# A change to a kernel

A Trainium2 kernel in Tile for eight cores. Each change is traced through the code before it is run; then its result is given, and at the end why.

## The inputs

From the reference program:

~~~python
D_MODEL = 1024
BATCH = 1
SEQ = 512
DEPTH = 2
CHUNK = 64
N_MIXERS = 2
N_SB_LAYERS = (DEPTH + 1) // 2
N_TM_LAYERS = DEPTH // 2
SB_HEADS = 16
SB_HEAD_DIM = D_MODEL // SB_HEADS
SB_QBLOCK = 128
TM_CHUNK = 128
TM_GROUPS = 8
TM_GROUP_DIM = D_MODEL // TM_GROUPS
D_FF = -(-8 * D_MODEL // (3 * 256)) * 256
EPS = 1e-6
kernel_name = "hybrid_stickbreak_tokenmlp_swiglu"
_drawn_inputs = setup_float32
def setup_float32(seed: int = 0) -> dict:
    key = jax.random.key(0)
    ks = jax.random.split(key, 24)
    D = D_MODEL
    def nrm(k, shape, s):
        return jax.random.normal(k, shape, jnp.float32) * s
    return {
        "x": nrm(ks[0], (BATCH, SEQ, D), 1.0),
        "c": nrm(ks[1], (BATCH, D), 1.0),
        "mix_ada_w": nrm(ks[2], (DEPTH, D, 3 * D), 0.5 * D ** -0.5),
        "mix_ada_b": nrm(ks[3], (DEPTH, 3 * D), 0.02),
        "mix_pre_g": 1.0 + nrm(ks[4], (DEPTH, D), 0.02),
        "mix_post_g": 1.0 + nrm(ks[5], (DEPTH, D), 0.02),
        "sb_w_qkv": nrm(ks[6], (N_SB_LAYERS, D, 3 * D), D ** -0.5),
        "sb_w_o": nrm(ks[7], (N_SB_LAYERS, D, D), D ** -0.5),
        "tm_w_in": nrm(ks[8], (N_TM_LAYERS, D, 2 * D), D ** -0.5),
        "tm_ln_g": 1.0 + nrm(ks[9], (N_TM_LAYERS, D), 0.02),
        "tm_w_s": nrm(ks[10], (N_TM_LAYERS, TM_GROUPS, TM_CHUNK, TM_CHUNK), TM_CHUNK ** -0.5),
        "tm_b_s": 1.0 + nrm(ks[11], (N_TM_LAYERS, TM_GROUPS, TM_CHUNK), 0.02),
        "tm_w_out": nrm(ks[12], (N_TM_LAYERS, D, D), D ** -0.5),
        "ffn_ada_w": nrm(ks[13], (DEPTH, D, 3 * D), 0.5 * D ** -0.5),
        "ffn_ada_b": nrm(ks[14], (DEPTH, 3 * D), 0.02),
        "ffn_pre_g": 1.0 + nrm(ks[15], (DEPTH, D), 0.02),
        "ffn_post_g": 1.0 + nrm(ks[16], (DEPTH, D), 0.02),
        "ffn_w_gate": nrm(ks[17], (DEPTH, D, D_FF), D ** -0.5),
        "ffn_w_up": nrm(ks[18], (DEPTH, D, D_FF), D ** -0.5),
        "ffn_w_down": nrm(ks[19], (DEPTH, D_FF, D), D_FF ** -0.5),
    }
def setup_float32(seed=0):
    import zlib
    import numpy as np
    out = dict(_drawn_inputs(seed))
    spreads = {}
    factors = {'mix_pre_g': 5.84,
     'mix_post_g': 6.536,
     'tm_ln_g': 59.49,
     'tm_b_s': 52.241,
     'ffn_pre_g': 5.039,
     'ffn_post_g': 22.288}
    for name, (base, spread) in spreads.items():
        noise = np.random.default_rng([zlib.crc32(name.encode()), seed]).standard_normal(out[name].shape)
        drawn = base * np.exp(spread * noise) if base else spread * noise
        out[name] = __import__('jax').numpy.asarray(drawn.astype(out[name].dtype))
    for name, factor in factors.items():
        out[name] = (out[name] * factor).astype(out[name].dtype)
    return out
def setup_inputs():
    return {k: jnp.asarray(v).astype(jnp.bfloat16) for k, v in setup_float32(0).items()}
~~~

## The kernel

This version passes the check below.

~~~python
import concourse.bass as bass
from concourse import mybir
AF = mybir.ActivationFunctionType
ALU = mybir.AluOpType
AX = mybir.AxisListType
BF = mybir.dt.bfloat16
F32 = mybir.dt.float32
F32R = mybir.dt.float32r
F16 = mybir.dt.float16
ET = mybir.EngineType
C8 = ("core_a", "core_b", "hbm")
GROUPS = [list(range(8))]
EPS = 1e-6
D = 1024
FF = 352
FILL = 0.6
BULK = 3.0
WINDOW = 0.1
LATE = 1.0
PRIO = {"ada": 0.0, "x": 0.0, "fold_v": 0.0, "v0": 0.0, "v1": 0.0, "zeros": 0.0, "vectors": 0.1, "later": 0.4, "later2": 0.4, "mix": 0.4, "att0": 0.0, "att1": 0.1, "loads": 0.5,
        "PG1": 1.0, "GN2": 0.0, "PG2": 1.0, "GN3": 1.0, "PG3": 2.0}
BULKS = [[3.0] * 4 for _ in range(4)]
STAGE = [[0.0, 0.0, 0.0, 0.0], [0.5, 0.5, 0.5, 0.5], [1.0, 1.0, 1.0, 1.0], [1.5, 1.5, 1.5, 1.5]]
HD = BF
FT = [(0, 128), (128, 128), (256, 96)]
HOP = {"PE": 0.25, "ACT": 0.22, "DVE": 0.18, "POOL": 0.1, "SP": 0.0}
def input_shard_spec():
    return {
        "mix_ada_w": (None, None, C8),
        "ffn_ada_w": (None, None, C8),
        "mix_ada_b": (None, C8),
        "ffn_ada_b": (None, C8),
        "sb_w_o": (None, C8, None),
        "tm_w_out": (None, C8, None),
        "ffn_w_gate": (None, None, C8),
        "ffn_w_up": (None, None, C8),
        "ffn_w_down": (None, C8, None),
        "tm_w_s": (None, C8, None, None),
        "tm_b_s": (None, C8, None),
        "tm_ln_g": (None, C8),
    }
class Weaver:
    def __init__(self):
        self.free = {"PE": 3.1, "ACT": 0.0, "DVE": 0.0, "POOL": 0.0, "SP": 0.0, "DMA": 0.0}
        self.ev = {}
        self.prio = dict(PRIO)
        self.bulk = {}
        self.sent = 0.0
        self.live = []
        self.table = None
        self.slots = []
    def level(self, c, stage):
        self.prio[f"c{c}"] = STAGE[c][stage]
        self.bulk[f"c{c}"] = BULKS[c][stage]
    def put(self, slots, t):
        for s in slots:
            s.t = t
            self.slots.append(s)
    def _find(self, n):
        self.slots.sort(key=lambda s: s.t)
        return self.slots[:n] if len(self.slots) >= n else None
    def _take(self, got):
        self.slots = self.slots[len(got):]
        return got
    def spawn(self, gen, name):
        self._step([gen, None, name], None)
    def _step(self, th, value):
        try:
            th[1] = th[0].send(value)
        except StopIteration:
            if th in self.live:
                self.live.remove(th)
            return
        if th not in self.live:
            self.live.append(th)
    def dma(self, t, dur):
        start = max(self.free["DMA"], t)
        self.free["DMA"] = start + dur
        return start + dur
    def _start(self, req):
        t = 0.0
        for w in req[2]:
            if isinstance(w, str):
                if w not in self.ev:
                    return None
                w = self.ev[w]
            t = max(t, w)
        if len(req) > 4:
            f = self._find(req[4])
            if f is None:
                return None
            t = max([t] + [s.t for s in f])
        return t
    def _switch(self, req, name):
        late = LATE if req[0] == "ACT" and len(req) > 3 and req[3] and req[3] != self.table else 0.0
        return late + (self.bulk.get(name, BULK) if len(req) > 3 and req[3] == "bulk" else 0.0)
    def run(self):
        while self.live:
            can = []
            for th in self.live:
                r = self._start(th[1])
                if r is None:
                    continue
                req = th[1]
                if isinstance(req[1], tuple):
                    own = HOP["DVE"] if req[0][0] == "+" else 0.0
                    at = {"DVE": r - own, "ACT": r}
                    e, d = min(zip(req[0].strip("+").split("/"), req[1]),
                               key=lambda a: max(at[a[0]], self.free[a[0]]) + a[1] + HOP[a[0]])
                    r = at[e]
                    req = (e, d) + tuple(req[2:])
                can.append((max(r, self.free[req[0]]), r + self.prio[th[2]] + self._switch(req, th[2]), th, req))
            assert can, "streams wait for each other"
            first = min(c[0] for c in can)
            s, _, th, req = min((c for c in can if c[0] <= first + WINDOW), key=lambda c: c[1])
            two = isinstance(th[1][1], tuple)
            if req[0] == "ACT" and len(req) > 3 and req[3] and req[3] != self.table:
                s = max(s, self.free["ACT"] + 1.3)
            if req[0] == "PE":
                self.idle(s - self.free["PE"])
            self.free[req[0]] = s + req[1]
            if req[0] == "ACT" and len(req) > 3 and req[3]:
                self.table = req[3]
            t = s + req[1] + HOP[req[0]]
            if len(req) > 4:
                t = (t, self._take(self._find(req[4])))
            self._step(th, (t, req[0]) if two else t)
class Slot:
    def __init__(self, tile_):
        self.t = 0.0
        self.f = tile_[:]
        self.b = tile_[:].bitcast(BF)
        self.h = tile_[:].bitcast(F16)
    def x(self, dt):
        return self.h if dt == F16 else self.b
def kernel(tc, ins, outs):
    nc = tc.nc
    out = outs[0]
    W = Weaver()
    with (
        tc.sbuf_pool(name="const", bufs=1) as cp,
        tc.psum_pool(name="ps", bufs=1) as pp,
        nc.allow_low_precision(reason="the sums of squares are rounded once, to the array's fp32r"),
    ):
        W.slots = [Slot(pp.tile([128, 512], F32, name=f"bank{i}")) for i in range(7)]
        warm = pp.tile([128, 512], F32, name="warm")
        made = {}
        def T(name, shape, dt):
            if name not in made:
                made[name] = cp.tile(shape, dt, name=name)
            return made[name]
        pid = nc.sync.partition_id()
        rowa = cp.tile([32, 128], BF, name="rowa")
        nc.vector.memset(rowa[:], 0.0)
        rows = cp.tile([96, 128], BF, name="rows")
        nc.vector.memset(rows[:], 0.0)
        def move(eng, dst, src):
            if eng == "ACT":
                nc.scalar.copy(dst, src)
            else:
                nc.vector.tensor_copy(dst, src)
        def vec_rows(eng, tile_, r0, ap, n):
            eng.dma_start(out=tile_[r0:r0 + n, :], in_=ap.rearrange("l (k f) -> (l k) f", f=128))
        vec_rows(nc.scalar, rowa, 0, ins["c"], 8)
        vec_rows(nc.scalar, rowa, 8, ins["mix_ada_b"], 6)
        vec_rows(nc.scalar, rowa, 16, ins["mix_pre_g"], 16)
        x64 = cp.tile([64, D], BF, name="x64")
        xv = ins["x"][0].rearrange("(tt s i) d -> tt s i d", tt=4, s=8)
        for tt in range(4):
            nc.sync.dma_start(out=x64[16 * tt:16 * tt + 16, :], in_=xv[tt, bass.ds(pid, 1)][0])
        ADA = [("mix_ada_w", 0), ("ffn_ada_w", 0), ("mix_ada_w", 1), ("ffn_ada_w", 1)]
        PRE = [16, 32, 24, 40]
        POST = [16, 48, 24, 56]
        SYNC = mybir.DependencyInfo(mybir.DependencyClass.Sync, mybir.DependencyReason.DATA)
        loads, lend = [], []
        def load(dst, src, us, after=None, t=0.0):
            d = nc.sync.dma_start(out=dst, in_=src)
            if after is not None:
                tc.add_manual_dep(d.ins, after.ins.name, SYNC, reason="load order")
            t = max(t, W.free["SP"])
            if len(loads) >= 7:
                w = 3 if len(loads) < 18 else 1
                tc.add_manual_dep(d.ins, loads[-w].ins.name, SYNC, reason="load window")
                t = max(t, lend[-w])
            W.free["SP"] = t + 0.45
            loads.append(d)
            lend.append(W.dma(t + 0.45, us) + 2.0)
            return lend[-1]
        def load_k(dst, src, us, **kw):
            v = src.rearrange("(k p) f -> p k f", p=128)
            load(dst[:, 0:4], v[:, 0:4], us, **kw)
            return load(dst[:, 4:8], v[:, 4:8], us)
        W.free["SP"] = 3.6
        wa = [cp.tile([128, 8, 384], BF, name=f"wa{a}") for a in range(4)]
        t_wa0 = load_k(wa[0][:], ins["mix_ada_w"][0], 1.2)
        wqkv = cp.tile([128, 8, 3, 128], BF, name="wqkv")
        qv = ins["sb_w_qkv"][0].rearrange("(k p) (n s f) -> n s p k f", p=128, n=3, s=8)
        for n in (1, 0):
            t_wqkv = load(wqkv[:, :, n, :], qv[n, bass.ds(pid, 1)][0], 1.46)
        identf = cp.tile([128, 128], F32, name="identf")
        nc.gpsimd.memset(identf[:], 0.0)
        nc.gpsimd.affine_select(out=identf[:], in_=identf[:], compare_op=ALU.not_equal, fill=1.0,
                                base=0, pattern=[[-1, 128]], channel_multiplier=1)
        ident16 = cp.tile([128, 128], F16, name="ident16")
        nc.vector.tensor_copy(ident16[:], identf[:])
        identr = cp.tile([128, 128], F32R, name="identr")
        nc.vector.tensor_copy(identr[:], identf[:])
        ident = cp.tile([128, 128], BF, name="ident")
        nc.vector.tensor_copy(ident[:], identf[:])
        mhalf = cp.tile([128, 1], F32, name="mhalf")
        nc.gpsimd.memset(mhalf[:], -0.5)
        tri = cp.tile([128, 128], F32, name="tri")
        nc.gpsimd.memset(tri[:], -1.0)
        negones = cp.tile([128, 128], F32R, name="negones")
        nc.vector.tensor_copy(negones[:], tri[:])
        nc.gpsimd.affine_select(out=tri[:], in_=tri[:], compare_op=ALU.is_ge, fill=0.0,
                                base=0, pattern=[[-1, 128]], channel_multiplier=1)
        uneg = cp.tile([128, 128], F32R, name="uneg")
        nc.vector.tensor_copy(uneg[:], tri[:])
        negm = cp.tile([128, 128], BF, name="negm")
        nc.gpsimd.memset(negm[:], -1e30)
        nc.gpsimd.affine_select(out=negm[:], in_=negm[:], compare_op=ALU.is_ge, fill=0.0,
                                base=0, pattern=[[-1, 128]], channel_multiplier=1)
        vec_rows(nc.gpsimd, rows, 16, ins["mix_post_g"], 16)
        vec_rows(nc.gpsimd, rows, 32, ins["ffn_pre_g"], 16)
        vec_rows(nc.gpsimd, rows, 48, ins["ffn_post_g"], 16)
        vec_rows(nc.gpsimd, rows, 64, ins["ffn_ada_b"], 6)
        vec_rows(nc.gpsimd, rows, 70, ins["tm_ln_g"], 1)
        brow = cp.tile([1, 128], BF, name="brow")
        nc.gpsimd.dma_start(out=brow[:], in_=ins["tm_b_s"][0])
        s16 = cp.tile([128, 16], F32, name="s16")
        nc.vector.tensor_reduce(s16[:], identf[:].rearrange("p (r i) -> p i r", r=8), axis=AX.X, op=ALU.add)
        bsum = cp.tile([128, 8, 16], F32R, name="bsum")
        nc.vector.tensor_copy(bsum[:], s16[:].unsqueeze(1).to_broadcast([128, 8, 16]))
        ssel = cp.tile([128, 2, 32], BF, name="ssel")
        nc.vector.memset(ssel[:], 0.0)
        zsel = cp.tile([64, 4, 2, 32], BF, name="zsel")
        nc.vector.memset(zsel[:], 0.0)
        for j in range(2):
            nc.vector.tensor_copy(ssel[:, j, 16 * j:16 * j + 16], s16[:])
            nc.vector.tensor_copy(zsel[:, :, j, 16 * j:16 * j + 16],
                                  identf[0:64, 0:64].rearrange("p (t i) -> p t i", t=4))
        ones1 = cp.tile([1, 128], BF, name="ones1")
        nc.vector.memset(ones1[:], 1.0)
        m0r = cp.tile([128, 8, 3], F32, name="m0r")
        m1r = cp.tile([128, 8, 3], F32, name="m1r")
        m2r = cp.tile([128, 8, 6], F32, name="m2r")
        h0r = [cp.tile([128, 8, 8, 32], F16, name=f"h0r{h}") for h in range(2)]
        hr = [cp.tile([128, 8, 8, 16], BF, name=f"hr{c}") for c in range(4)]
        dr = [cp.tile([128, D], BF, name=f"dr{c}") for c in range(4)]
        sr = [cp.tile([128, 8, 6], F32, name=f"sr{c}") for c in range(4)]
        fr = [cp.tile([128, 8, 128], BF, name=f"fr{c}") for c in range(4)]
        shared = [m0r[:], m1r[:], m2r[:]] + [t[:] for t in h0r + hr + dr + sr + fr]
        wo = cp.tile([128, D], BF, name="wo")
        wgu = [cp.tile([128, 8, 2, FF], BF, name=f"wgu{l}") for l in range(2)]
        wd = [cp.tile([128, 3, D], BF, name=f"wd{l}") for l in range(2)]
        win = cp.tile([128, 8, 2, 128], BF, name="win")
        wsr = cp.tile([128, 128], BF, name="wsr")
        wout = cp.tile([128, D], BF, name="wout")
        with tc.collective(replica_groups=GROUPS, shared_outs=shared, sems=41) as cc:
            sems = iter(cc.sems)
            def send(dst, src, pat, us, kind="repeat", **kw):
                s = next(sems)
                inc = cc.remote_dma_broadcast_einops(dst, src, remote_sem=s, **{kind: pat}, **kw)
                cc.wait_inc(s, inc, acquire=[dst])
                W.sent = max(W.sent, W.free["POOL"] + 0.85) + us
                return W.sent + 0.35
            gA = cp.tile([128, 32], F32, name="gA")
            gT = cp.tile([128, 96], F32, name="gT")
            sc = cp.tile([128, 8, 2], BF, name="sc")
            ms = cp.tile([128, 12], F32, name="ms")
            xr = [cp.tile([128, 128], F32, name=f"xr{c}") for c in range(4)]
            GT = cp.tile([128, 8], F32, name="GT")
            shl = cp.tile([128, 8, 2], BF, name="shl")
            row = {(k, a): cp.tile([128, 128], F32, name=f"{k}{a}") for k in ("PG", "GN") for a in range(4)}
            shift = [None] * 4
            wq16 = cp.tile([128, 8, 3, 128], F16, name="wq16")
            bq = cp.tile([128, 2], F32, name="bq")
            bv = cp.tile([128, 1], F32, name="bv")
            wsT = cp.tile([128, 128], BF, name="wsT")
            bb = cp.tile([128, 128], F32, name="bb")
            qT = cp.tile([128, 512], F32R, name="qT")
            kT = [cp.tile([128, 512], F32R, name=f"kT{i}") for i in range(2)]
            jkt = cp.tile([128, 1], F32, name="jkt")
            vS = cp.tile([128, 4, 128], BF, name="vS")
            def ada_mv(a, t):
                t, sl = yield ("PE", 0.6, [t, "silu_c"], "bulk", 1)
                ps = sl[0].f[:, 0:6].rearrange("p (j e) -> p j e", e=2)
                for j in range(3):
                    for k in range(8):
                        nc.tensor.matmul(ps[:, j, :], wa[a][:, k, j * 128:(j + 1) * 128], sc[:, k, :],
                                         start=(k == 0), stop=(k == 7))
                t = yield ("DVE", 0.27, [t] if a % 2 == 0 else [t, "gT"])
                m3 = T(f"m3{a}", [128, 3], F32)
                b0 = 64 + 3 * (a // 2)
                bsrc = gA[:, 8 + 3 * (a // 2):11 + 3 * (a // 2)] if a % 2 == 0 else gT[:, b0:b0 + 3]
                nc.vector.tensor_tensor(m3[:], ps[:, :, 0], bsrc, ALU.add)
                nc.vector.tensor_tensor(ms[:, 3 * a:3 * a + 3], ps[:, :, 1], m3[:], ALU.add)
                W.put(sl, t)
                return t
            def ada_g(m24, t):
                t = yield ("DVE", 0.2, [t])
                nc.vector.scalar_tensor_tensor(GT[:], m24[:, 8:16], 1.0, gA[:, 16:24], ALU.add, ALU.mult)
                nc.vector.tensor_copy(shl[:, :, 0], m24[:, 0:8])
                t = yield ("DVE", 0.1, [])
                nc.vector.tensor_tensor(shl[:, :, 1], m24[:, 0:8], shl[:, :, 0], ALU.subtract)
                return t
            def ada_rows(a, kind, src, t):
                t = yield ("DVE", 0.34, [t, "gT"])
                pg = T(f"{kind}col{a}", [128, 8], F32)
                if kind == "PG":
                    nc.vector.tensor_tensor(pg[:], src, gT[:, POST[a]:POST[a] + 8], ALU.mult)
                else:
                    nc.vector.scalar_tensor_tensor(pg[:], src, 1.0, (gT if a % 2 else gA)[:, PRE[a]:PRE[a] + 8],
                                                   ALU.add, ALU.mult)
                bc = T(f"bc{kind}{a % 2}", [128, 8, 16], F32R)
                nc.vector.tensor_copy(bc[:], pg[:].unsqueeze(2).to_broadcast([128, 8, 16]))
                t, sl = yield ("PE", 0.1, [t], None, 1)
                ps = sl[0].f
                nc.tensor.matmul(ps[:, 0:128], bc[:].rearrange("p o i -> p (o i)"), identr[:], start=True, stop=True)
                t, e = yield ("DVE/ACT", (0.2, 0.17), [t])
                move(e, row[kind, a][:], ps[:, 0:128])
                W.put(sl, t)
                W.ev[f"{kind}{a}"] = t
            def bias_mv(cols, t):
                sl = None
                for c, (f, m) in enumerate(cols):
                    if sl is None:
                        t, sl = yield ("PE", 0.21, [t], None, 1)
                        ps = sl[0].f[:, 0:2 * len(cols)].rearrange("p (j e) -> p j e", e=2)
                    else:
                        t = yield ("PE", 0.21, [])
                    for k in range(8):
                        nc.tensor.matmul(ps[0:m, c, :], f(k), shl[:, k, :], start=(k == 0), stop=(k == 7))
                return sl, ps, t
            def bias_out(dst, sl, ps, t, groups):
                t = yield ("DVE", 0.1 * len(groups), [t])
                for c0, c1, m in groups:
                    nc.vector.tensor_reduce(dst[0:m, c0:c1], ps[0:m, c0:c1, :], axis=AX.X, op=ALU.add)
                W.put(sl, t)
                return t
            def start():
                jk = [T(f"jk{i}", [64, 512], BF) for i in range(2)]
                ss = T("ss0", [64, 2], F32)
                tA = yield ("ACT", 0.6, [5.6], "exp")
                nc.scalar.activation(jk[0][:], x64[:, 0:512], AF.Square, accum_out=ss[:, 0:1])
                yield ("DVE", 0.65, [5.6])
                nc.vector.scalar_tensor_tensor(jk[1][:], x64[:, 512:1024], 1.0, x64[:, 512:1024], ALU.mult, ALU.mult,
                                               accum_out=ss[:, 1:2])
                t = yield ("DVE", 0.14, [tA])
                v = T("v0", [64, 1], F32)
                nc.vector.tensor_scalar(v[:], ss[:, 0:1], ss[:, 1:2], 1.0 / D, ALU.add, ALU.mult)
                nc.vector.tensor_scalar(v[:], v[:], EPS, None, ALU.add)
                t = yield ("POOL", 0.5, [t])
                r = T("r0", [64, 1], F32)
                nc.gpsimd.tensor_tensor(r[:], v[:], mhalf[0:64], ALU.pow)
                t = yield ("DVE", 0.35, [t])
                xn = T("xn0", [64, D], F16)
                nc.vector.tensor_scalar(xn[:], x64[:], r[:], None, ALU.mult)
                t, sl = yield ("PE", 0.4, [t], None, 1)
                tp = sl[0].h[:, 0:512].rearrange("p (k t) -> p k t", k=8)
                for k in range(8):
                    nc.tensor.transpose(tp[:, k, :], xn[:, k * 128:(k + 1) * 128], ident16[0:64, 0:64])
                hs = T("hs0", [128, 2, 8, 32], F16)
                tA = yield ("DVE", 0.33, [t])
                nc.vector.tensor_copy(hs[:, 0], tp[:, :, 0:32])
                tB = yield ("ACT", 0.3, [t])
                nc.scalar.copy(hs[:, 1], tp[:, :, 32:64])
                W.put(sl, max(tA, tB))
                yield ("POOL", 0.15, [tA])
                W.ev["h0A"] = send(h0r[0][:].rearrange("p r k t -> p r (k t)"),
                                   hs[:, 0].rearrange("p k t -> p (k t)"), "R p f -> S p R f", 1.46)
                yield ("POOL", 0.15, [tB, "m0_sent"])
                W.ev["h0B"] = send(h0r[1][:].rearrange("p r k t -> p r (k t)"),
                                   hs[:, 1].rearrange("p k t -> p (k t)"), "R p f -> S p R f", 1.46)
                W.spawn(load_stream(), "loads")
            def start_ada():
                t, sl = yield ("PE", 0.1, [4.8], None, 1)
                rt = sl[0].b
                nc.tensor.transpose(rt[:, 0:32], rowa[:], ident[0:32, 0:32])
                t = yield ("DVE", 0.3, [t])
                nc.vector.tensor_copy(gA[:], rt[:, 0:32])
                W.put(sl, t)
                ex = cp.tile([128, 8], F32, name="ex")
                nc.vector.tensor_scalar(ex[:], gA[:, 0:8], -1.0, 80.0, ALU.mult, ALU.min)
                t = yield ("ACT", 0.1, [t], "exp")
                nc.scalar.activation(ex[:], ex[:], AF.Exp)
                t = yield ("DVE", 0.9, [t])
                nc.vector.tensor_scalar(ex[:], ex[:], 1.0, None, ALU.add)
                nc.vector.reciprocal(ex[:], ex[:])
                sf = cp.tile([128, 8], F32, name="sf")
                nc.vector.tensor_tensor(sf[:], ex[:], gA[:, 0:8], ALU.mult)
                nc.vector.tensor_copy(sc[:, :, 0], sf[:])
                nc.vector.tensor_tensor(sc[:, :, 1], sf[:], sc[:, :, 0], ALU.subtract)
                W.ev["silu_c"] = t
                t = yield from ada_mv(0, t_wa0)
                yield ("POOL", 0.15, [t])
                t = send(m0r[:], ms[:, 0:3], "R p f -> S p R f", 0.05)
                W.ev["m0_sent"] = t
                m24 = m0r[:].rearrange("p r j -> p (r j)")
                t = yield from ada_g(m24, t)
                W.spawn(fold_qkv(max(t, t_wqkv)), "ada")
                W.spawn(fold_v(t), "fold_v")
                W.spawn(bias_v(t), "fold_v")
                sl, ps, t = yield from bias_mv([((lambda k, n=n: wqkv[:, k, n, :]), 128) for n in range(2)], t)
                t = yield from bias_out(bq, sl, ps, t, [(0, 2, 128)])
                t = yield ("DVE", 0.1, [t])
                nc.vector.tensor_scalar(bq[:, 0:1], bq[:, 0:1], 0.125, None, ALU.mult)
                W.ev["bq"] = t
                yield from ada_rows(0, "PG", m24[:, 16:24], t)
            def fold_qkv(t):
                for k in range(8):
                    yield ("DVE", 0.18, [t])
                    nc.vector.tensor_scalar(wq16[:, k, 0:2].rearrange("p n f -> p (n f)"),
                                            wqkv[:, k, 0:2].rearrange("p n f -> p (n f)"), GT[:, k:k + 1], None,
                                            ALU.mult)
                W.ev["wq16"] = W.free["DVE"] - 0.7
            def fold_v(t):
                for k in range(8):
                    t1, e = yield ("DVE/ACT", (0.12, 0.22), [t, "wv"])
                    if e == "ACT":
                        nc.scalar.activation(wq16[:, k, 2], wqkv[:, k, 2], AF.Copy, scale=GT[:, k:k + 1])
                    else:
                        nc.vector.tensor_scalar(wq16[:, k, 2], wqkv[:, k, 2], GT[:, k:k + 1], None, ALU.mult)
                W.ev["wv16"] = t1
            def bias_v(t):
                yield ("PE", 0.0, [t, "wv"])
                sl, ps, t = yield from bias_mv([((lambda k: wqkv[:, k, 2, :]), 128)], t)
                W.ev["bv"] = yield from bias_out(bv, sl, ps, t, [(0, 1, 128)])
            def zeros():
                yield ("DVE", 0.7, [2.0])
                for i in range(2):
                    z = slice(64 - 64 * i, 128 - 64 * i)
                    nc.vector.tensor_scalar(kT[i][z, :], mhalf[z, 0:1].to_broadcast([64, 512]), 0.0, None, ALU.mult)
            def vectors():
                t, sl = yield ("PE", 0.1, [15.0], None, 1)
                rt = sl[0].b
                nc.tensor.transpose(rt[:, 0:96], rows[:], ident[0:96, 0:96])
                t = yield ("DVE", 0.2, [t])
                nc.vector.tensor_copy(gT[:], rt[:, 0:96])
                W.put(sl, t)
                W.ev["gT"] = t
                t, sl = yield ("PE", 0.64, [20.0], "bulk", 1)
                for c in range(4):
                    o = sl[0].f[:, 128 * c:128 * c + 128]
                    for j in range(2):
                        for q in range(4):
                            nc.tensor.matmul(o[32 * q:32 * q + 32, :], zsel[:, c, j, :],
                                             x64[:, (2 * q + j) * 128:(2 * q + j + 1) * 128],
                                             start=(j == 0), stop=(j == 1), skip_group_check=True)
                t = yield ("DVE", 0.8, [t])
                for c in range(4):
                    nc.vector.tensor_copy(xr[c][:], sl[0].f[:, 128 * c:128 * c + 128])
                W.put(sl, t)
            lt = {}
            def load_stream():
                yield ("SP", 0.0, [])
                trig = cc.last_trigger
                W.ev["wv"] = load(wqkv[:, :, 2, :], qv[2, bass.ds(pid, 1)][0], 1.46, after=trig, t=W.free["POOL"] + 1.0)
                W.ev["wa1"] = load_k(wa[1][:], ins[ADA[1][0]][ADA[1][1]], 1.2)
                load(wo[:], ins["sb_w_o"][0], 0.8)
                def ffn(l):
                    for n, nm in ((0, "ffn_w_gate"), (1, "ffn_w_up")):
                        v = ins[nm][l].rearrange("(k p) f -> p k f", p=128)
                        load(wgu[l][:, 0:4, n, :], v[:, 0:4], 1.1)
                        t = load(wgu[l][:, 4:8, n, :], v[:, 4:8], 1.1)
                    W.ev[f"wgu{l}"] = t
                    for f, (f0, fm) in enumerate(FT):
                        t = load(wd[l][0:fm, f, :], ins["ffn_w_down"][l, f0:f0 + fm, :], 0.8)
                    W.ev[f"wd{l}"] = t
                ffn(0)
                wv_ = ins["tm_w_in"][0].rearrange("(k p) (n s f) -> n s p k f", p=128, n=2, s=8)
                for n in range(2):
                    t = load(win[:, :, n, :], wv_[n, bass.ds(pid, 1)][0], 1.46)
                W.ev["win"] = t
                W.ev["wsr"] = load(wsr[:], ins["tm_w_s"][0, 0], 0.2)
                for a in (2, 3):
                    W.ev[f"wa{a}"] = load_k(wa[a][:], ins[ADA[a][0]][ADA[a][1]], 1.2)
                load(wout[:], ins["tm_w_out"][0], 0.8)
                ffn(1)
            def later():
                t = yield from ada_mv(1, "wa1")
                W.prio["later"] = PRIO["later2"]
                yield ("POOL", 0.15, [t])
                t = send(m1r[:], ms[:, 3:6], "R p f -> S p R f", 0.05)
                m24 = m1r[:].rearrange("p r j -> p (r j)")
                shift[1] = m24[:, 0:8]
                W.ev["sh1"] = t
                yield from ada_rows(1, "GN", m24[:, 8:16], t)
                W.spawn(ada_rows(1, "PG", m24[:, 16:24], t), "PG1")
                yield from ada_mv(2, "wa2")
                t = yield from ada_mv(3, "wa3")
                yield ("POOL", 0.15, [t])
                t = send(m2r[:], ms[:, 6:12], "R p f -> S p R f", 0.07)
                t = yield ("DVE", 0.15, [t])
                m2 = cp.tile([128, 2, 8, 3], F32, name="m2")
                nc.vector.tensor_copy(m2[:], m2r[:].rearrange("p r (a j) -> p a r j", a=2))
                for a in (2, 3):
                    mm = m2[:, a - 2].rearrange("p r j -> p (r j)")
                    shift[a] = mm[:, 0:8]
                    W.ev[f"sh{a}"] = t
                    W.spawn(ada_rows(a, "GN", mm[:, 8:16], t), f"GN{a}")
                    W.spawn(ada_rows(a, "PG", mm[:, 16:24], t), f"PG{a}")
                W.prio["later"] = PRIO["mix"]
                t, sl = yield ("PE", 0.1, ["wsr"], None, 1)
                ps = sl[0].b
                nc.tensor.transpose(ps[:, 0:128], wsr[:], ident[:])
                t = yield ("DVE", 0.3, [t])
                nc.vector.tensor_copy(wsT[:], ps[:, 0:128])
                nc.vector.memset(wsT[64:128, 0:64], 0.0)
                W.put(sl, t)
                t, sl = yield ("PE", 0.1, [], None, 1)
                ps = sl[0].f
                nc.tensor.matmul(ps[:, 0:128], ones1[:], brow[:], start=True, stop=True)
                t = yield ("DVE", 0.2, [t])
                nc.vector.tensor_copy(bb[:], ps[:, 0:128])
                W.ev["mix"] = t
                W.put(sl, t)
            BANKS = [[[(0, 0, 256, 0), (1, 128, 128, 256)]],
                     [[(0, 256, 256, 0), (1, 256, 256, 256)], [(2, 256, 256, 0), (3, 384, 128, 256)]]]
            def attention(h):
                hs = slice(h * 256, h * 256 + 256)
                t0 = f"h0{'AB'[h]}"
                mov = [h0r[h][:, :, k, :].rearrange("p r (t i) -> p t r i", t=2) for k in range(8)]
                tq, sq = [], {}
                for n in (1, 0):
                    for kk in (0, 4):
                        if n not in sq:
                            t, sq[n] = yield ("PE", 0.52, [t0, "wq16"], "bulk" if h else None, 1)
                        else:
                            t = yield ("PE", 0.52, [], "bulk" if h else None)
                        for k in range(kk, kk + 4):
                            nc.tensor.matmul(sq[n][0].f[:, 0:256], wq16[:, k, n, :], mov[k],
                                             start=(k == 0), stop=(k == 7))
                    tq.append(t)
                W.spawn(values(h, t0, mov), f"v{h}")
                tk = yield ("DVE", 0.78, [tq[0], "bq"])
                for i in range(2):
                    pr = slice(64 * i, 64 * i + 64)
                    nc.vector.tensor_scalar(kT[i][pr, hs], sq[1][0].f[pr, 0:256], bq[pr, 1:2], None, ALU.add)
                W.put(sq[1], tk)
                tq = yield ("ACT", 0.36, [tq[1], "bq"])
                nc.scalar.activation(qT[:, hs], sq[0][0].f[:, 0:256], AF.Identity, scale=0.125, bias=bq[:, 0:1])
                W.put(sq[0], tq)
                W.ev[f"qkv{h}"] = max(tq, tk)
                res = {}
                for i in range(2):
                    res[i] = []
                    for bank in BANKS[h]:
                        t, sz = yield ("PE", 0.4, [max(tq, tk), f"qkv{h - 1}" if h else 0.0], None, 1)
                        z = sz[0].f
                        first = True
                        for (s, c0, w, off) in bank:
                            nc.tensor.matmul(z[:, off:off + w], kT[i][:, s * 128:(s + 1) * 128], qT[:, c0:c0 + w],
                                             start=first, stop=False, skip_group_check=True)
                            first = False
                            if s * 128 >= c0:
                                d = off + s * 128 - c0
                                nc.tensor.matmul(z[:, d:d + 128], ident[:], negm[:], start=False, stop=False,
                                                 skip_group_check=True)
                        wt = bank[-1][2] + bank[-1][3]
                        key = f"{h}{i}{bank[0][0]}"
                        L = T(f"L{key}", [128, 512], F32R)
                        W.spawn(softplus(h, key, z, L, wt, t), f"att{h}")
                        res[i].append((z, L, wt, bank, f"L{key}", sz, key))
                exps = []
                for i in range(2):
                    blocks = [(r[0], r[1]) + b + (r[4], m) for m, r in enumerate(res[i]) for b in r[3]]
                    for j, (z, L, s, c0, w, off, t, m) in enumerate(blocks):
                        later_ = blocks[j + 1:]
                        n = w + sum(b[4] for b in later_)
                        t = yield ("PE", n / 1900, [t] + [b[6] for b in later_])
                        nc.tensor.matmul(z[:, off:off + w], uneg[:], L[:, off:off + w], start=False,
                                         stop=not later_, skip_group_check=True)
                        for e, (z2, L2, s2, t2, w2, off2, _, _) in enumerate(later_):
                            nc.tensor.matmul(z[:, off + t2 - c0:off + t2 - c0 + w2], negones[:], L2[:, off2:off2 + w2],
                                             start=False, stop=(e == len(later_) - 1), skip_group_check=True)
                        if j + 1 == len(blocks) or blocks[j + 1][7] != m:
                            z, L, wt, bank, _, sz, key = res[i][m]
                            a = T(f"a{key}", [128, 512], BF)
                            exps.append((i, m, a, wt, bank, f"a{key}"))
                            W.spawn(exp(key, z, a, wt, sz, t, h == 0 and i == 1), f"att{h}")
                so = None
                for i, m, a, wt, bank, ready in exps:
                    if so is None:
                        t, so = yield ("PE", 0.03 + wt / 1350, [ready, f"vS{h}"], None, 1)
                        o = so[0].f
                    else:
                        t = yield ("PE", 0.03 + wt / 1350, [ready, f"vS{h}"])
                    for e, (s, c0, w, off) in enumerate(bank):
                        c0 -= 256 * h
                        nc.tensor.matmul(o[64 * i:64 * i + 64, c0:c0 + w], vS[:, s, 64 * i:64 * i + 64],
                                         a[:, off:off + w], start=(m == 0 and e == 0),
                                         stop=(m == len(res[i]) - 1 and e == len(bank) - 1), skip_group_check=True)
                os_ = T(f"os{h}", [128, 256], BF)
                for c in range(2):
                    t2, e = yield ("DVE/ACT", (0.2, 0.17), [t])
                    move(e, os_[:, c * 128:c * 128 + 128], o[:, c * 128:c * 128 + 128])
                    W.ev[f"os{2 * h + c}"] = t2
                    W.level(2 * h + c, 0)
                    W.spawn(chain(2 * h + c, os_[:, c * 128:c * 128 + 128], f"os{2 * h + c}"), f"c{2 * h + c}")
                W.put(so, t2)
            def values(h, t0, mov):
                sv = None
                for kk in range(0, 8, 2):
                    if kk:
                        t = yield ("PE", 0.25, [], "bulk")
                    else:
                        t, sv = yield ("PE", 0.25, [t0, "wv16"], "bulk", 1)
                    for k in range(kk, kk + 2):
                        nc.tensor.matmul(sv[0].f[:, 0:256], wq16[:, k, 2, :], mov[k], start=(k == 0), stop=(k == 7))
                vT = T(f"vT{h}", [128, 256], BF)
                t = yield ("DVE", 0.39, [t, "bv"])
                nc.vector.tensor_scalar(vT[:], sv[0].f[:, 0:256], bv[:], None, ALU.add)
                W.put(sv, t)
                t, sv = yield ("PE", 0.15, [t], None, 1)
                vt = sv[0].b[:, 0:256].rearrange("p (c d) -> p c d", c=2)
                for c in range(2):
                    nc.tensor.transpose(vt[:, c, :], vT[:, c * 128:(c + 1) * 128], ident[:])
                t, e = yield ("DVE/ACT", (0.2, 0.27), [t])
                move(e, vS[:, 2 * h:2 * h + 2, :], vt)
                W.put(sv, t)
                W.ev[f"vS{h}"] = t
            def softplus(h, key, z, L, wt, t):
                W.ev[f"L{key}"] = yield ("ACT", 0.2 + wt / 1830, [t, "expA"] if h else [t], "softplus")
                nc.scalar.activation(L[:, 0:wt], z[:, 0:wt], AF.Softplus)
            def exp(key, z, a, wt, sz, t, last):
                t = yield ("ACT", 0.2 + wt / 1830, [t], "exp")
                nc.scalar.activation(a[:, 0:wt], z[:, 0:wt], AF.Exp)
                W.put(sz, t)
                W.ev[f"a{key}"] = t
                if last:
                    W.ev["expA"] = t
            def partial(a, c, lhs, rhs, t):
                part = T(f"part{c}", [128, D], BF)
                sl = []
                for f, (l_, ready) in enumerate(lhs):
                    last = f == len(lhs) - 1
                    for n in range(2):
                        if not f:
                            t1, s1 = yield ("PE", 0.26, [ready, t], None if last else "bulk", 1)
                            sl += s1
                        else:
                            t1 = yield ("PE", 0.26, [ready], None if last else "bulk")
                        nc.tensor.matmul(sl[n].f, l_, rhs(f, n), start=(f == 0), stop=last)
                        if last:
                            W.spawn(part_copy(a, c, n, part, sl[n], t1), f"c{c}")
                yield ("POOL", 0.15, [f"p{a}{c}0", f"p{a}{c}1"])
                return send(dr[c][:], part[:], "R (S i) c -> S (R i) c", 0.73, "rearrange")
            def part_copy(a, c, n, part, s, t):
                h = slice(512 * n, 512 * n + 512)
                t, e = yield ("DVE/ACT", (0.6, 0.48), [t])
                move(e, part[:, h], s.f)
                W.put([s], t)
                W.ev[f"p{a}{c}{n}"] = t
            def rstd(c, ss, st, t):
                t = yield ("PE", 0.05, [t])
                nc.tensor.matmul(st, bsum[:].rearrange("p o i -> p (o i)"), ss, start=True, stop=True,
                                 skip_group_check=True)
                v = T(f"v_{c}", [128, 1], F32)
                t = yield ("DVE", 0.07, [t])
                nc.vector.tensor_scalar(v[:], st, 1.0 / D, EPS, ALU.mult, ALU.add)
                r = T(f"r_{c}", [128, 1], F32)
                t = yield ("POOL", 0.5, [t])
                nc.gpsimd.tensor_tensor(r[:], v[:], mhalf[:], ALU.pow)
                return r, t
            def post(a, c, x, t, xdt=F32):
                t, sy = yield ("PE", 0.22, [t], None, 1)
                y = sy[0].f
                for j in range(2):
                    for q in range(4):
                        nc.tensor.matmul(y[32 * q:32 * q + 32, 0:128], ssel[:, j, :],
                                         dr[c][:, (2 * q + j) * 128:(2 * q + j + 1) * 128],
                                         start=(j == 0), stop=(j == 1), skip_group_check=True)
                ss = T(f"ss_{c}", [128, 2], F32R)
                jk = T(f"jc{c}", [128, 128], BF)
                t1 = yield ("ACT", 0.27, [t])
                nc.scalar.activation(jk[:], y[:, 0:128], AF.Square, accum_out=ss[:, 0:1])
                yg = T(f"yg_{c}", [128, 128], F32)
                yield ("DVE", 0.2, [t, f"PG{a}"])
                nc.vector.tensor_tensor(yg[:], y[:, 0:128], row["PG", a][:], ALU.mult)
                r, t = yield from rstd(c, ss[:, 0:1], y[:, 128:129], t1)
                xn = T(f"xc{c}{xdt}", [128, 128], xdt)
                t = yield ("DVE", 0.26, [t])
                nc.vector.scalar_tensor_tensor(xn[:], yg[:], r[:], x, ALU.mult, ALU.add)
                if a == 3:
                    W.put(sy, t)
                return xn, sy, ss, t
            def norm_send(a, c, x, sy, ss, t):
                jk = T(f"jc{c}", [128, 128], BF)
                t, e = yield ("+DVE/ACT", (0.27, 0.3), [t])
                if e == "ACT":
                    nc.scalar.activation(jk[:], x[:], AF.Square, accum_out=ss[:, 1:2])
                else:
                    nc.vector.scalar_tensor_tensor(jk[:], x[:], 1.0, x[:], ALU.mult, ALU.mult, accum_out=ss[:, 1:2])
                r, t = yield from rstd(c, ss[:, 1:2], sy[0].f[:, 129:130], t)
                W.put(sy, t)
                xn = T(f"xn_{c}", [128, 128], HD)
                t = yield ("DVE", 0.26, [t, f"GN{a}"])
                nc.vector.scalar_tensor_tensor(xn[:], x[:], r[:], row["GN", a][:], ALU.mult, ALU.mult)
                t, sl = yield ("PE", 0.1, [t], None, 1)
                tv = sl[0].x(HD)[:, 0:128]
                nc.tensor.transpose(tv, xn[:], (ident16 if HD == F16 else ident)[:])
                hs = T(f"hs_{c}", [128, 128], BF)
                t = yield ("DVE", 0.2, [t, f"sh{a}"])
                nc.vector.tensor_tensor(hs[:].rearrange("p (o i) -> p o i", o=8), tv.rearrange("p (o i) -> p o i", o=8),
                                        shift[a].unsqueeze(2).to_broadcast([128, 8, 16]), ALU.add)
                W.put(sl, t)
                yield ("POOL", 0.15, [t])
                return send(hr[c][:].rearrange("p r k i -> p r (k i)"), hs[:], "R p f -> S p R f", 0.73)
            def ffn(l, c, a, t):
                lhs = []
                def act(f, fm, sl, at, t):
                    ps = sl[0].f
                    gh = T(f"gh{c}{f}", [128, 128], F32)
                    th = T(f"th{c}{f}", [128, 128], F32)
                    if "table" not in made:
                        made["table"] = 1
                        yield ("ACT", 0.1, [], "gelu")
                        nc.scalar.activation(jkt[:], mhalf[:], AF.Gelu_apprx_tanh)
                    tt = yield ("ACT", 0.17, [t], "gelu")
                    nc.scalar.activation(th[0:fm], ps[0:fm, 0:128], AF.Tanh, scale=0.5)
                    t2 = yield ("DVE", 0.2, [tt])
                    nc.vector.scalar_tensor_tensor(gh[0:fm], th[0:fm], 1.0, ps[0:fm, 0:128], ALU.add, ALU.mult)
                    tt = yield ("DVE", 0.2, [t2])
                    nc.vector.scalar_tensor_tensor(at[0:fm], ps[0:fm, 128:256], 0.5, gh[0:fm], ALU.mult, ALU.mult)
                    W.put(sl, tt)
                    W.ev[f"act{l}{c}{f}"] = tt
                for f, (f0, fm) in enumerate(FT):
                    sl = None
                    for n in range(2):
                        for kk in (0, 4):
                            if sl is None:
                                t1, sl = yield ("PE", 0.265, [t, f"wgu{l}"], "bulk", 1)
                                ps = sl[0].f
                            else:
                                t1 = yield ("PE", 0.265, [], "bulk")
                            for k in range(kk, kk + 4):
                                nc.tensor.matmul(ps[0:fm, n * 128:(n + 1) * 128], wgu[l][:, k, n, f0:f0 + fm],
                                                 hr[c][:, :, k, :], start=(k == 0), stop=(k == 7))
                    at = T(f"act{c}{f}", [128, 128], BF)
                    lhs.append((at[0:fm, :], f"act{l}{c}{f}"))
                    W.spawn(act(f, fm, sl, at, t1), f"c{c}")
                return (yield from partial(a, c, lhs,
                                           lambda f, n: wd[l][0:FT[f][1], f, n * 512:(n + 1) * 512], W.ev[f"wd{l}"]))
            def gate(c, sl, t):
                uT = T(f"uT_{c}", [128, 128], BF)
                t = yield ("ACT", 0.17, [t], "gelu")
                nc.scalar.activation(uT[:], sl[0].f[:, 0:128], AF.Gelu_apprx_tanh)
                W.put(sl, t)
                W.ev[f"uT{c}"] = t
            def token_mix(c, t):
                tt, sl = {}, {}
                for n in (1, 0):
                    for kk in (0, 4):
                        if kk:
                            tt[n] = yield ("PE", 0.265, [], "bulk")
                        else:
                            _, sl[n] = yield ("PE", 0.265, [t, "win"], "bulk", 1)
                        for k in range(kk, kk + 4):
                            nc.tensor.matmul(sl[n][0].f[:, 0:128], win[:, k, n, :], hr[c][:, :, k, :],
                                             start=(k == 0), stop=(k == 7))
                    if not n:
                        W.spawn(gate(c, sl[0], tt[0]), f"c{c}")
                vT = T(f"vTm_{c}", [128, 128], BF)
                t = yield ("ACT", 0.17, [tt[1]], "gelu")
                nc.scalar.activation(vT[:], sl[1][0].f[:, 0:128], AF.Gelu_apprx_tanh)
                W.put(sl[1], t)
                t, sg = yield ("PE", 0.1, [t], None, 1)
                vg = sg[0].b[:, 0:128]
                nc.tensor.transpose(vg, vT[:], ident[:])
                st = T(f"bst_{c}", [128, 6], F32)
                t = yield ("DVE", 0.2, [t])
                nc.vector.bn_stats(st[:], vg)
                yield ("POOL", 0.15, [t])
                t = send(sr[c][:], st[:], "R p f -> S p R f", 0.07)
                mv = T(f"mv_{c}", [128, 2], F32)
                t = yield ("DVE", 0.32, [t])
                nc.vector.bn_aggr(mv[:], sr[c][:])
                ve = T(f"ve_{c}", [128, 1], F32)
                nc.vector.tensor_scalar(ve[:], mv[:, 1:2], EPS, None, ALU.add)
                rv = T(f"rv_{c}", [128, 1], F32)
                t = yield ("POOL", 0.5, [t])
                nc.gpsimd.tensor_tensor(rv[:], ve[:], mhalf[:], ALU.pow)
                vn = T(f"vn_{c}", [128, 128], BF)
                t = yield ("DVE", 0.25, [t])
                nc.vector.tensor_scalar(vn[:], vg, mv[:, 0:1], rv[:], ALU.subtract, ALU.mult)
                W.put(sg, t)
                t, sl = yield ("PE", 0.1, [t, "mix"], None, 1)
                sv = sl[0].f
                nc.tensor.matmul(sv[:, 0:128], vn[:], wsT[:], start=True, stop=True)
                t1 = T(f"t1_{c}", [128, 128], F32)
                t = yield ("DVE", 0.3, [t])
                nc.vector.scalar_tensor_tensor(t1[:], sv[:, 0:128], gT[:, 70:71], bb[:], ALU.mult, ALU.add)
                W.put(sl, t)
                ys = T(f"ys_{c}", [128, 128], BF)
                uT = T(f"uT_{c}", [128, 128], BF)
                W.ev[f"ys{c}"] = yield ("DVE", 0.3, [t, f"uT{c}"])
                nc.vector.tensor_tensor(ys[:], t1[:], uT[:], ALU.mult)
                return (yield from partial(2, c, [(ys[:], f"ys{c}")], lambda f, n: wout[:, n * 512:(n + 1) * 512], 0.0))
            def chain(c, o, t):
                t = yield from partial(0, c, [(o, t)], lambda f, n: wo[:, n * 512:(n + 1) * 512], 0.0)
                x, sy, ss, t = yield from post(0, c, xr[c][:], t)
                W.level(c, 1)
                t = yield from norm_send(1, c, x, sy, ss, t)
                t = yield from ffn(0, c, 1, t)
                x, sy, ss, t = yield from post(1, c, x[:], t)
                W.level(c, 2)
                t = yield from norm_send(2, c, x, sy, ss, t)
                t = yield from token_mix(c, t)
                x, sy, ss, t = yield from post(2, c, x[:], t)
                W.level(c, 3)
                t = yield from norm_send(3, c, x, sy, ss, t)
                t = yield from ffn(1, c, 3, t)
                x, sy, ss, t = yield from post(3, c, x[:], t, BF)
                yield ("POOL", 0.15, [t])
                t = send(fr[c][:], x[:], "R (o i) f -> S (R i) o f", 0.73, sizes={"o": 8, "i": 16})
                yield ("SP", 0.0, [t])
                nc.sync.dma_start(out=out[0, 128 * c:128 * c + 128, :], in_=fr[c][:].rearrange("p o f -> p (o f)"))
            def idle(us):
                for _ in range(int(us * FILL / 0.066)):
                    nc.tensor.matmul(warm[:, 0:128], ident[:], ident[:], start=True, stop=True)
            W.idle = idle
            with tc.manual_schedule(engines={ET.PE, ET.Activation, ET.DVE, ET.Pool, ET.SP}):
                W.spawn(start_ada(), "ada")
                W.spawn(start(), "x")
                W.spawn(zeros(), "zeros")
                W.spawn(vectors(), "vectors")
                W.spawn(later(), "later")
                W.spawn(attention(0), "att0")
                W.spawn(attention(1), "att1")
                W.run()
~~~

## The check

Each version is built for the chip and then run in the instruction-level simulator with its race detector on. The run must end, and the outputs must be finite and agree with the reference within bounds. A version can fail by a data race, a semaphore race, a deadlock, NaN or inf, wrong values, a read of memory that it has not written, or a refusal by the build. The simulator fills memory that was never written with NaN and refuses most reads of bytes that still belong to an earlier tile. Tile gives a tile its slot at its first write; tiles of one tag take their slots in the order in which the code first writes them, while other ready work may be reordered; a deadlock over slots is found when the kernel is built. The race detector takes semaphore waits and drains, with what follows from them, as order. Queue order serves between TensorE's matmuls and transposes, except in the row-tile case below; on another engine it does not order a compute instruction's write after an earlier compute instruction's read, whatever the distance. It also counts as data races, when nothing orders them, two engines on one PSUM bank and 32-partition quadrant, reads included; two matmuls from different row tiles of one tiling mode into one bank and quadrant; and two Pool instructions in which different Q7 cores both read or both write the same 16 partitions, the cores being counted from each operand's start partition. A wait on an engine's compute instruction covers its earlier compute instructions. Most reads of SBUF or PSUM bytes last written under another tensor's name are refused, padding included.

## Change 1, to the kernel above

~~~diff
--- before.py
+++ after.py
@@ -14,13 +14,13 @@
 D = 1024
 FF = 352
 FILL = 0.6
-BULK = 3.0
-WINDOW = 0.1
-LATE = 1.0
-PRIO = {"ada": 0.0, "x": 0.0, "fold_v": 0.0, "v0": 0.0, "v1": 0.0, "zeros": 0.0, "vectors": 0.1, "later": 0.4, "later2": 0.4, "mix": 0.4, "att0": 0.0, "att1": 0.1, "loads": 0.5,
-        "PG1": 1.0, "GN2": 0.0, "PG2": 1.0, "GN3": 1.0, "PG3": 2.0}
-BULKS = [[3.0] * 4 for _ in range(4)]
-STAGE = [[0.0, 0.0, 0.0, 0.0], [0.5, 0.5, 0.5, 0.5], [1.0, 1.0, 1.0, 1.0], [1.5, 1.5, 1.5, 1.5]]
+BULK = 7.15
+WINDOW = 0.0
+LATE = 7.84
+PRIO = {"ada": 4.14, "x": -0.32, "fold_v": -2.02, "v0": -2.76, "v1": 1.91, "zeros": 8.81, "vectors": 2.99, "later": 0.93, "later2": -3.17,
+        "mix": -8.51, "att0": -10.53, "att1": 3.18, "loads": 3.16, "PG1": 0.36, "GN2": 2.53, "PG2": 9.12, "GN3": 1.81, "PG3": -1.35}
+BULKS = [[-9.03, -13.07, 16.45, 28.91], [2.92, 1.61, -9.74, 9.88], [18.64, 6.19, -15.68, 2.35], [7.44, 7.02, 5.5, 15.72]]
+STAGE = [[-8.94, -7.46, -5.5, 3.42], [-1.81, 0.96, 7.08, 15.22], [4.21, 4.06, 2.37, 0.68], [10.84, 0.62, 6.15, 1.33]]
 HD = BF
 FT = [(0, 128), (128, 128), (256, 96)]
 HOP = {"PE": 0.25, "ACT": 0.22, "DVE": 0.18, "POOL": 0.1, "SP": 0.0}
~~~

### Trace

**Step 1, the hunk.** One hunk, constants only: `BULK` 3.0→7.15, `WINDOW` 0.1→0.0, `LATE` 1.0→7.84, and new `PRIO`, `BULKS` and `STAGE`. They feed `_switch`, `level` and the sort key in `run`. No tile, shape, operand or index changes. The order in which generators are resumed can change, and with it the emission order on every engine, the assignment of the seven `Slot` banks, the order of `next(sems)`, and the DVE or ACT choice of `move`.

**Step 2, names.** Every name given to `spawn` needs a `PRIO` entry: `ada`, `x`, `zeros`, `vectors`, `later`, `att0/1`, `fold_v`, `v0/1`, `loads`, `PG1`, `GN2`, `PG2`, `GN3`, `PG3` are all there. `later2` and `mix` are there too. `c0..c3` come from `W.level` before the spawn, out of 4×4 tables. No KeyError.

**Step 3, what the key decides.** `c[0] <= first + WINDOW` with 0.0 leaves only requests with the smallest start. Priorities therefore settle exact ties, mostly requests already waiting for the same busy engine. A request ready on an idle engine is taken first whatever its priority. Every string wait is set in the same generator step as the writing instruction or later, so event-guarded reads stay behind their writes in any order. The unguarded pairs remain: `zeros`→`kT`, `xr`→`post(0)`, `wo`/`wout`, `vS0` in `attention(1)`, and the shared `bc` tiles.

**Step 4, kT.** Can `zeros`, now 8.81, come after a score matmul that reads all 128 partitions of `kT[i]`? First trip of `run`: `zeros` starts at max(2.0, 0)=2.0; `start_ada` at 4.8; `start` at 5.6; `vectors` at 15.0; `later`, `att0` and `att1` wait on unset events. The minimum is 2.0 with one member, so `zeros` is emitted first of all.

**Step 5, loads.** `wo` and `wout` have no event. `load_stream` is spawned after h0B and asks `("SP", 0.0, [])`. Its start is `free["SP"]`, set by the early loads to roughly 5.4, below every other request by then, so it is the very next step. One step emits all the loads, before any `partial`. The direct lookup `W.ev[f"wd{l}"]` is set there too. `after=trig` and the load window point only backwards.

**Step 6, vS.** `attention(1)` multiplies by `vS[:, s]` for s=0..3 but waits only on `vS1`. Could `values(0)` write slots 0 and 1 later? `v0` is spawned after att0's q and k matmuls, v1 after att1's. Both wait on `wv16`. On a tie v0 has key r−2.76+7.15 and v1 r+1.91+7.15, so v0 leads on PE and then on DVE. The margin is several microseconds of modelled time. No forbidding event exists.

**Step 7, bc tiles.** `bcPG1` serves PG1 and PG3. If PG3's DVE write were emitted between PG1's write and its matmul, PG1 would be wrong. PG1 is spawned before `ada_mv(2, "wa2")`; PG3 after two more ada matmuls and the m2 broadcast. PG1's PE key is an old r plus 0.36, and it also starts whenever PE is idle. `bcPG0`: PG0 is asked near 16, PG2 much later. `bcGN1`: GN1 finishes inside `later` before GN3 is spawned. Order kept.

**Step 8, xr.** `vectors` writes `xr[c]`; `post(0, c, xr[c][:], t)` reads it with no event. This is the one place that could give a read of unwritten memory. The PE request is r=20 "bulk", key 20+2.99+7.15=30.14, plus a slot. Rough times: att0 q/k matmuls near 14–16, softplus and exp to about 21, `os` about 23, `partial` then `send` (0.85+0.73+0.35 plus copies) about 26, then `post`'s matmul, square, rstd, a 0.5 Pool op, and the reading DVE op about 28.

Does `vectors` starve on PE? It loses ties to att1's accumulations (r+3.18) and c0's partial (r−17.97). But each of these accumulations waits on the softplus events `L{key}` of its blocks. In a gap before such an event the accumulation's start exceeds `free["PE"]`, so with WINDOW 0.0 the earlier start of `vectors` wins.

Does it starve on slots? att1 can hold 4 z banks, leaving 3. c0 and c1 partials want 2 each and win equal-slot ties. They return them after the copies, and neither chain holds one during the roughly 2 us of its send. A bank is free then.

Its 0.8 DVE write has no gate but its own `t`, and DVE has gaps while c0 waits for the send and the Pool power. Modelled time puts it before 28, though no line enforces it.

**Step 9, slot deadlock.** Hold-and-ask places: `partial` holds 1 asking a second; `token_mix` holds 1 (`sl[1]`); attention holds `sq[1]` while asking for `sq[0]`, and later z banks. `norm_send` puts `sy` before asking. Before att0's first output copy there are no chains: att0 has at most 1 z while asking for its second, att1 at most 4, total 5 plus transient banks returned without another bank. Afterwards att1 asks with at most 3 z, plus chains 0 and 1 with one each: 5. With four chains: 4. Seven suffice. `expA` needs only att0's own exps. The `assert can` does not fire by this.

**Step 10, sends.** `sems=41`: h0A, h0B, m0, m1, m2 are 5; each chain has 4 partials, 3 norms, 1 `sr`, 1 `fr` = 9; 5+36=41. The schedule does not depend on `pid`, so all cores take the semaphores in the same order. `dr[c]` is refilled only after the next hr exchange, which each core sends after reading dr; likewise `hr[c]`. These orders are inside one chain and do not move.

**Step 11, PSUM and bits.** A bank is `put` only after its last reader has been emitted, so a new owner follows in program order and gets waits. The Trainium skill's PSUM page says a `first_mm` matmul clears bits over the whole bank in the written quadrants, not data; each bank has one owner, and in `post` the statistic columns start after the y columns are complete. Interleaving other threads touches other banks. The Pool powers all start at partition 0, so cores agree on partitions.

**Step 12, weighing.** Emission stays topological: each instruction depends on earlier emitted ones, so no hang is expected. The riskiest access is `xr[c]` in `post(0)`; it rests on `yield ("PE", 0.64, [20.0], "bulk", 1)` being taken in a PE gap well before the first post, the rule `c[0] <= first + WINDOW` making that certain once PE and a bank are free. If the estimate were off, G would be met first. A pass is forecast.

Verdict before the run: it passes the check (chance of passing: 87 in 100).

### Result

The version read memory that it had not written, or went out of bounds.

~~~text
concourse.bass_interp.WorkerFailure: Worker process crashed during simulation: 1 (exit code 1), 2 (exit code 1), 4 (exit code 1), 6 (exit code 1), 7 (exit code 1), 8 (exit code 1)
Worker 1 raised RuntimeError: Attempt to read data for sbuf tensor xr0_211 (id: 62) accessed memory that's uninitialized
(The other workers' errors are in this exception's `raised`, and on stderr.)
~~~

## Trying a fix

The message names tensor xr0_211 (id 62) on worker 1: SBUF tile xr[0] was read while uninitialized. Its only writer is the copy loop in `vectors`; its reader is `post(0, 0, xr[0][:], t)`, whose last DVE operation adds `x`. Step 8 names this pair but trusts modelled time. The request `("PE", 0.64, [20.0], "bulk", 1)` now carries 20 + 2.99 + 7.15 = 30.14, whereas `STAGE[0][0]` is -8.94, so the new `PRIO`, `BULK` and `STAGE` values likely let chain 0 be emitted first. A repair must force the copies before the read under any constants. An event awaited by `post` before it takes a bank does so. The same slip exists for `vS0` in `attention(1)` and for the reused `bc` tiles; both get events too.

~~~diff
--- before.py
+++ after.py
@@ -307,5 +307,6 @@
                 return t
             def ada_rows(a, kind, src, t):
-                t = yield ("DVE", 0.34, [t, "gT"])
+                prev = [f"{kind}{a - 2}"] if (kind, a) in (("PG", 2), ("PG", 3), ("GN", 3)) else []
+                t = yield ("DVE", 0.34, [t, "gT"] + prev)
                 pg = T(f"{kind}col{a}", [128, 8], F32)
                 if kind == "PG":
@@ -452,4 +453,5 @@
                 for c in range(4):
                     nc.vector.tensor_copy(xr[c][:], sl[0].f[:, 128 * c:128 * c + 128])
+                W.ev["xr"] = t
                 W.put(sl, t)
             lt = {}
@@ -584,8 +586,8 @@
                 for i, m, a, wt, bank, ready in exps:
                     if so is None:
-                        t, so = yield ("PE", 0.03 + wt / 1350, [ready, f"vS{h}"], None, 1)
+                        t, so = yield ("PE", 0.03 + wt / 1350, [ready, "vS0", f"vS{h}"], None, 1)
                         o = so[0].f
                     else:
-                        t = yield ("PE", 0.03 + wt / 1350, [ready, f"vS{h}"])
+                        t = yield ("PE", 0.03 + wt / 1350, [ready, "vS0", f"vS{h}"])
                     for e, (s, c0, w, off) in enumerate(bank):
                         c0 -= 256 * h
@@ -666,5 +668,5 @@
                 return r, t
             def post(a, c, x, t, xdt=F32):
-                t, sy = yield ("PE", 0.22, [t], None, 1)
+                t, sy = yield ("PE", 0.22, [t, "xr"], None, 1)
                 y = sy[0].f
                 for j in range(2):
~~~

`post` cannot resume its first request until the four `xr` copies are emitted, so Tile sees write before read. It waits without a bank, and attention and the partials return theirs, leaving one of seven for `vectors`. The awaited `vS0`, `PG0`, `PG1` and `GN1` depend on nothing that waits for them. The 41 semaphores and the memory total stay the same. The remaining risk is another fault hidden behind the first, since the order of emission shifts. Chance of passing: 88 in 100.

The patched version was refused by the build.

~~~text
(Matmult: I-734)Source Kernel "test_kernel:timed_kernel"File "kernel.py",line 660 [INTERNAL_ERROR] [NCC_IXCG864] ISA check failed - Please open a support ticket at https:/issues/new. You may also be able to obtain more information using the 'XLA_IR_DEBUG' and 'XLA_HLO_DEBUG' environment variables.
~~~

### A second try, on top of the first

The first try moved the run from the uninitialized read of xr0_211 to a build refusal, so it does not show whether that patch cured the read. The new message, an ISA check on Matmult I-734 at line 660, names no field. Counted through the patched listing, that line falls likely on the matmul of `rstd`: stationary `bsum` and a one-column `ss`, both F32R. The first try changed no operand there, only the order, because `"xr"` held back the whole of `post`, its matmuls included. Only the last DVE operation of `post` reads `x`. A repair can guard that reader alone, leaving the matmuls where change 1 put them, and use plain F32 for this one-column sum, so that no fp32r rule applies to it. That the form matters is likely, not proven.

~~~diff
--- before.py
+++ after.py
@@ -231,5 +231,5 @@
         s16 = cp.tile([128, 16], F32, name="s16")
         nc.vector.tensor_reduce(s16[:], identf[:].rearrange("p (r i) -> p i r", r=8), axis=AX.X, op=ALU.add)
-        bsum = cp.tile([128, 8, 16], F32R, name="bsum")
+        bsum = cp.tile([128, 8, 16], F32, name="bsum")
         nc.vector.tensor_copy(bsum[:], s16[:].unsqueeze(1).to_broadcast([128, 8, 16]))
         ssel = cp.tile([128, 2, 32], BF, name="ssel")
@@ -668,5 +668,5 @@
                 return r, t
             def post(a, c, x, t, xdt=F32):
-                t, sy = yield ("PE", 0.22, [t, "xr"], None, 1)
+                t, sy = yield ("PE", 0.22, [t], None, 1)
                 y = sy[0].f
                 for j in range(2):
@@ -675,5 +675,5 @@
                                          dr[c][:, (2 * q + j) * 128:(2 * q + j + 1) * 128],
                                          start=(j == 0), stop=(j == 1), skip_group_check=True)
-                ss = T(f"ss_{c}", [128, 2], F32R)
+                ss = T(f"ss_{c}", [128, 2], F32)
                 jk = T(f"jc{c}", [128, 128], BF)
                 t1 = yield ("ACT", 0.27, [t])
@@ -684,5 +684,5 @@
                 r, t = yield from rstd(c, ss[:, 0:1], y[:, 128:129], t1)
                 xn = T(f"xc{c}{xdt}", [128, 128], xdt)
-                t = yield ("DVE", 0.26, [t])
+                t = yield ("DVE", 0.26, [t, "xr"])
                 nc.vector.scalar_tensor_tensor(xn[:], yg[:], r[:], x, ALU.mult, ALU.add)
                 if a == 3:
~~~

The read of `xr` still cannot be emitted before the four copies. While waiting, a chain holds one bank; with two chains and four score banks in `attention(1)` that is six of seven, so `vectors` can take the last. Later, four chains hold four. F32 has the size of F32R, so space is unchanged, and the sums lose no precision. The main risk is that the refusal has another source, since its message names no rule. Chance of passing: 60 in 100.

The patched version passed the check.

The pass confirms that the read of `xr` now waits for its copies; the patched version was not run on a chip. The wait cures the fault. The F32 sums, which give up part of the kernel's fp32r use, and the `vS0` and `bc` waits were not tested alone. By the line numbers of the diffs, line 660 is the matmul of `rstd`, but that its fp32r form was the fault, or that F32 cured it, is not proven. "leaving the matmuls where change 1 put them" overstates: other added waits remain. `kT` still has no event.

## Why change 1 failed

Tile draws a dependency from program order, so a read emitted before its write waits for nothing. The base constants protected this read: `vectors` asked with 23.1, below chain 0's key near 26. With the new ones chain 0 wins PE ties until r = 39.08. The schedule is not printed, so which ties or waits for a bank delayed `vectors` is not shown. A chip would be harmed: the emitted program adds bytes not yet holding x.

The trace in hindsight. Step 8 found the ungated pair but closed it on estimated times: "if the estimate were off" was left to step 12, and "a bank is free then" counted only att1's z banks and the partials' banks. It assumed a PE gap would come, and step 12 called WINDOW's rule certain. Its own 30.14 against c0's key shows that `vectors` loses every PE tie with c0 whose r is below 39.08. For DVE it looked only for gaps, though chain 0 leads there by 11.93 at equal readiness.

Its "r−17.97" is also false. In `partial(0, ...)` the single lhs is the last one, so the request carries None, not "bulk", and the key is r − 8.94.

Step 3 was right that the ties are mostly requests waiting for the same busy engine; step 8 set this aside for a gap left by att1, though any other PE request waiting in that gap still ties with `vectors`. The base kernel had the same ungated read. Steps 6 and 7 likewise rested the `vS` and `bc` orders on keys and times; no run reported a fault there, and the patched version gives both pairs events. Step 8's "the one place that could give a read of unwritten memory" passed over `vS`. Its "Modelled time puts it before 28" and step 12's "Emission stays topological" are false too: the read of `xr[0]` was emitted before its write.

To carry over. When a change retunes the priorities of a scheduler that fixes emission order, list every read, and every rewrite of a shared tile, that neither an event nor the order within one generator puts after the access it must follow, and treat one guarded only by estimated times as unprotected; compare the keys of the two sides, and count the free slots.
